# A change to a kernel

A Trainium2 kernel in Tile. Each change is traced through the code before it is run; then its result is given, and at the end why.

## The inputs

From the reference program:

~~~python
D_MODEL = 1024
BATCH = 1
SEQ = 256
DEPTH = 2
CHUNK = 64
D_MIX = D_MODEL
POOL_WINDOWS = (2, 4, 8, 16)
N_POOL_GROUPS = len(POOL_WINDOWS)
D_POOL = D_MIX // 4
POOL_GC = D_POOL // N_POOL_GROUPS
D_SGU = D_MIX // 2
SGU_HEADS = 4
SGU_HD = D_SGU // SGU_HEADS
SGU_BLOCK = 128
D_CONV = D_MIX - D_POOL - D_SGU
CONV_W = 3
D_IN = D_POOL + 2 * D_SGU + 3 * D_CONV
SPLITS = (D_POOL, D_POOL + D_SGU, D_POOL + 2 * D_SGU, D_POOL + 2 * D_SGU + D_CONV, D_POOL + 2 * D_SGU + 2 * D_CONV)
D_FF = (7 * D_MODEL) // 2
N_EXPERTS = 8
TOP_K = 2
N_DENSE = (DEPTH + 1) // 2
N_MOE = DEPTH // 2
EPS = 1e-6
kernel_name = "hybrid_pool_sgu_shortconv_moe"
_drawn_inputs = setup_inputs
def setup_inputs(seed: int = 0) -> dict:
    key = jax.random.key(seed)
    ks = jax.random.split(key, 24)
    def nrm(k, shape, scale):
        return jax.random.normal(k, shape, jnp.float32) * scale
    return {
        "x": nrm(ks[0], (BATCH, SEQ, D_MODEL), 1.0),
        "norm1_g": 1.0 + nrm(ks[1], (DEPTH, D_MODEL), 0.05),
        "w_in": nrm(ks[2], (DEPTH, D_MODEL, D_IN), D_MODEL ** -0.5),
        "pool_w": nrm(ks[3], (DEPTH, N_POOL_GROUPS, POOL_GC, POOL_GC), POOL_GC ** -0.5),
        "pool_scale": 1.0 + nrm(ks[4], (DEPTH, D_POOL), 0.1),
        "sgu_ln_g": 1.0 + nrm(ks[5], (DEPTH, D_SGU), 0.05),
        "sgu_ln_b": nrm(ks[6], (DEPTH, D_SGU), 0.02),
        "sgu_w": nrm(ks[7], (DEPTH, SGU_HEADS, SGU_BLOCK, SGU_BLOCK), SGU_BLOCK ** -0.5),
        "sgu_b": 1.0 + nrm(ks[8], (DEPTH, SGU_HEADS, SGU_BLOCK), 0.05),
        "conv_w": nrm(ks[9], (DEPTH, CONV_W, D_CONV), CONV_W ** -0.5),
        "group_g": 1.0 + nrm(ks[10], (DEPTH, D_MIX), 0.05),
        "w_out": nrm(ks[11], (DEPTH, D_MIX, D_MODEL), D_MIX ** -0.5),
        "norm2_g": 1.0 + nrm(ks[12], (DEPTH, D_MODEL), 0.05),
        "ffn_w_gate": nrm(ks[13], (N_DENSE, D_MODEL, D_FF), D_MODEL ** -0.5),
        "ffn_w_up": nrm(ks[14], (N_DENSE, D_MODEL, D_FF), D_MODEL ** -0.5),
        "ffn_w_down": nrm(ks[15], (N_DENSE, D_FF, D_MODEL), D_FF ** -0.5),
        "router_w": nrm(ks[16], (N_MOE, D_MODEL, N_EXPERTS), D_MODEL ** -0.5),
        "router_b": nrm(ks[17], (N_MOE, N_EXPERTS), 0.01),
        "moe_w_gate": nrm(ks[18], (N_MOE, N_EXPERTS, D_MODEL, D_FF), D_MODEL ** -0.5),
        "moe_w_up": nrm(ks[19], (N_MOE, N_EXPERTS, D_MODEL, D_FF), D_MODEL ** -0.5),
        "moe_w_down": nrm(ks[20], (N_MOE, N_EXPERTS, D_FF, D_MODEL), D_FF ** -0.5),
        "final_g": 1.0 + nrm(ks[21], (D_MODEL,), 0.05),
    }
def setup_inputs(seed=0):
    import zlib
    import numpy as np
    out = dict(_drawn_inputs(seed))
    spreads = {}
    factors = {'sgu_ln_b': 3.386, 'router_b': 4.577}
    for name, (base, spread) in spreads.items():
        noise = np.random.default_rng([zlib.crc32(name.encode()), seed]).standard_normal(out[name].shape)
        drawn = base * np.exp(spread * noise) if base else spread * noise
        out[name] = __import__('jax').numpy.asarray(drawn.astype(out[name].dtype))
    for name, factor in factors.items():
        out[name] = (out[name] * factor).astype(out[name].dtype)
    return out
~~~

## The kernel

This version passes the check below. Parts that the changes do not touch are left out, as marked.

~~~python
from contextlib import ExitStack
import concourse.bass as bass
import concourse.tile as tile
from concourse import mybir
from concourse._compat import with_exitstack
F32 = mybir.dt.float32
F32R = mybir.dt.float32r
BF16 = mybir.dt.bfloat16
I32 = mybir.dt.int32
AF = mybir.ActivationFunctionType
ALU = mybir.AluOpType
AX = mybir.AxisListType
PSUM = bass.MemoryType.PSUM
P = 128
D = 1024
T = 256
NB = T // P
KD = D // P
FF = 3584
NPAN = FF // 512
NE = 8
EPS = 1e-6
PAD = 16
OFF = 1000.0
NEG = -3.0e38
C_PS, C_CW, C_GA, C_GC, C_SB, C_RW = 0, 4, 16, 20, 24, 32
# ... lines 27 to 39 stand in the diff
    mxs = ExitStack()
    mx = mxs.enter_context(tc.tile_pool(name="mx", bufs=1))
    ps = ctx.enter_context(tc.tile_pool(name="ps", bufs=4, space=PSUM))
    def bank(tag, name):
        return ps.tile([P, 512], F32, tag=tag, name=name)
    order = []
    def add_mixer(l):
        order.extend(w_in[l * 8 + i] for i in range(8))
# ... lines 48 to 62 stand in the diff
        for kind, e, n in steps:
            src = {"G": g, "U": u, "D": d}[kind]
            order.extend(src[(e * NPAN + n) * 2 + i] for i in range(2))
    dense_steps, moe_steps = panel_steps(1), panel_steps(NE)
    add_mixer(0)
    add_ffn(dense_steps, w_gate, w_up, w_down)
    add_mixer(1)
    moe0 = 2 * len(order)
    add_ffn(moe_steps, m_gate, m_up, m_down)
# ... lines 72 to 91 stand in the diff
    def w_conv(j, eng=None):
        while pos[1] < min(j, 2 * NW):
# ... lines 94 to 114 stand in the diff
            w_conv(i + NWC)
        h, lo = conv.pop(i)
        return (h.rearrange("p (k n) -> p k n", k=k), lo.rearrange("p (k n) -> p k n", k=k))
    def group(k, n):
        first = pos[2]
        w_conv(first + NWC)
        return [piece(k, True) for _ in range(n)]
    def release(chain, n=NWC):
        with ExitStack() as st:
            for ins in chain:
                st.enter_context(tc.issue_after(ins.ins))
            w_conv(min(pos[2] + NWC, pos[1] + n))
    def mm3(o, xh, xl, wh, wl, start, stop):
        nc.tensor.matmul(o, xh, wh, start=start, stop=False)
        nc.tensor.matmul(o, xl, wh, start=False, stop=False)
        nc.tensor.matmul(o, xh, wl, start=False, stop=stop)
    xs = cst.tile([P, NB, D], F32, name="xs")
    con = cst.tile([P, N_CON], F32, name="con")
    par = cst.tile([P, C_WS], F32, name="par")
    rcnt = mx.tile([P, 2, T], F32, name="rcnt")
    wsT = mx.tile([P, 2, 4, P], F32, name="wsT")
    nc.sync.dma_start(xs[:, 0, :512], x[:P, :512])
    nc.scalar.dma_start(con[:, :P], consts[:, :P])
    nc.scalar.dma_start(par, params[:, :C_WS])
    w_dma(1, lambda: nc.sync.dma_start(xs[:, 0, 512:], x[:P, 512:]))
    nc.sync.dma_start(xs[:, 1], x[P:])
    w_dma(2)
    w_dma(4)
    nc.sync.dma_start(wsT, params[:, C_WS:].rearrange("p (l h i) -> p l h i", l=2, h=4))
    nc.sync.dma_start(con[:, P:], consts[:, P:K_RC])
    nc.sync.dma_start(rcnt, consts[:, K_RC:].rearrange("p (c t) -> p c t", c=2))
    def load_rows(l, eng):
        lnr = mx.tile([P, D], F32, tag="lnr", name=f"lnr{l}")
        eng.dma_start(lnr, rows[l].partition_broadcast(P))
        gbr = mx.tile([P, 512], F32, tag="gbr", name=f"gbr{l}")
        eng.dma_start(gbr, rows_s[l].partition_broadcast(P))
        return lnr, gbr
# ... lines 152 to 157 stand in the diff
    mhalf = cst.tile([P, 2], F32, name="mhalf")
    nc.vector.memset(mhalf, -0.5)
    nc.scalar.copy(mhalf[:, 1:2], mhalf[:, 0:1])
    ones_b = cst.tile([P, P], BF16, name="ones_b")
    nc.vector.memset(ones_b, 1.0)
    tri_b = cst.tile([P, P], BF16, name="tri_b")
    rwg = cst.tile([P, KD, NE], F32, name="rwg")
    def load_rest():
        nc.vector.tensor_copy(tri_b, con[:, K_TRI:K_TRI + P])
        nc.gpsimd.memset(wsT[64:, :, :, :64], 0.0)
        nc.vector.tensor_tensor(scg, par[:, C_PS:C_PS + 4], par[:, C_GA:C_GA + 4], op=ALU.mult)
        nc.vector.tensor_tensor(rwg, par[:, C_RW:C_RW + 64].rearrange("p (k e) -> p k e", k=KD),
                                par[:, C_N2 + 8:C_N2 + 16].unsqueeze(2).to_broadcast([P, KD, NE]), op=ALU.mult)
# ... lines 171 to 176 left out
    rb_t = cst.tile([P, NE], F32, name="rb_t")
    nc.gpsimd.dma_start(rb_t, rb.partition_broadcast(P))
    scg = cst.tile([P, 4], F32, name="scg")
    apad = mx.tile([P, 2, PAD + T], F32, name="apad")
    nc.gpsimd.memset(apad[:, :, :PAD], 0.0)
    s_t = mx.tile([P, 2, PAD + T], F32, name="s_t")
    nc.gpsimd.memset(s_t[:, :, :PAD], 0.0)
    t_t = mx.tile([P, 2, PAD + T], F32, name="t_t")
    nc.gpsimd.memset(t_t[:, :, :PAD], 0.0)
# ... lines 186 to 192 stand in the diff
        return (r, i) if ins else r
    last_junk = []
    def stats(b, nm, ins=False):
        junk = t2(f"junk{nm}{b}", BF16)
        last_junk[:] = [junk]
        ss = [col(f"ss{nm}{b}{i}") for i in range(2)]
        for i in range(2):
            q = slice(i * 512, (i + 1) * 512)
            nc.scalar.activation(junk, xs[:, b, q], AF.Square, scale=1.0 / 32.0, accum_out=ss[i])
        tot = col(f"tot{nm}{b}")
        nc.vector.scalar_tensor_tensor(tot, ss[0], EPS, ss[1], op0=ALU.add, op1=ALU.add)
        if ins:
            return (tot, *rstd_of(tot, f"rs{nm}{b}", True))
        return tot, rstd_of(tot, f"rs{nm}{b}")
    def transpose4(src, i, nm, tag="mm"):
        pt = bank(tag, f"tr{nm}")
        for c in range(4):
            nc.tensor.transpose(pt[:, c * P:(c + 1) * P], src[:, (i * 4 + c) * P:(i * 4 + c + 1) * P], ident)
        return pt
    def split(hi, lo, pt):
        return (nc.scalar.copy(hi, pt),
                nc.vector.tensor_tensor(lo, pt, hi.bitcast(F32), op=ALU.subtract))
    def big(name, dt=F32R):
        return sb.tile([P, KD, T], dt, tag="big", name=name, bufs=4)
# ... lines 217 to 228 left out
    def token_products(acc, hT, lT, groups, between=None):
        k0 = 0
        for gi, n in enumerate(groups):
            ws = group(2, n) if n > 1 else [piece(2)]
            for b in range(NB):
                tk = slice(b * P, (b + 1) * P)
                for j in range(2 * n):
                    kk = k0 + j
                    wh, wl = ws[j // 2]
# ... lines 238 to 241 left out
    def channel_products(acc, hT, lT):
        for c in range(2):
            wh, wl = piece(8)
# ... lines 245 to 260 left out
    def mixer(l, hT, lT, tots, rss, after):
        def token_panel(nm, tag):
            acc = [bank(tag, f"{nm}{l}{b}") for b in range(NB)]
            token_products(acc, hT, lT, (3, 1) if nm == "v" else (1, 1, 1, 1))
            return acc
        def channel_panel(nm, tag="mm"):
# ... lines 267 to 272 left out
        pv = token_panel("v", "dn")
# ... lines 274 to 289 left out
        pu = token_panel("u", "mm")
        us = []
# ... lines 292 to 346 left out
        for b in range(NB):
            pt = transpose4(ybs[b], 0, f"yb{l}{b}", "dn").rearrange("p (c t) -> p c t", c=4)
# ... lines 349 to 352 left out
        py = bank("dn", f"py{l}").rearrange("p (c t) -> p c t", c=2)
# ... lines 354 to 383 left out
        def project(acc, b, k, w, first, last):
            wh, wl = w
            tk = slice(b * P, (b + 1) * P)
            for n in range(2):
                q = slice(n * 512, (n + 1) * 512)
                mm3(acc[b][n], yT[:, k, tk], yTl[:, k, tk], wh[:, 0, q], wl[:, 0, q], first, last)
        def project_out(acc, b, r):
            for n in range(2):
                q = slice(n * 512, (n + 1) * 512)
                nc.vector.scalar_tensor_tensor(xs[:, b, q], acc[b][n], r[b], xs[:, b, q], op0=ALU.mult, op1=ALU.add)
        def accs(tag, nm):
            return [[bank(tag, f"o{nm}{l}{b}{n}") for n in range(2)] for b in range(NB)]
        ab = accs("dn", "b")
# ... lines 397 to 403 left out
        rc_s = group_rstd(sqc, "c")
        aa = accs("mm", "a")
        w = piece(1)
        for b in range(NB):
            project(aa, b, 0, w, True, False)
# ... lines 409 to 415 stand in the diff
            project(aa, b, 1, ws[0], False, True)
            with tc.high_priority():
                project_out(aa, b, ra_s)
            project(ac, b, 6, ws[1], True, False)
            project(ac, b, 7, ws[2], False, True)
# ... lines 421 to 425 left out
            elif b == 0:
                release(ch, 1)
    def dense_ffn(hT, lT, rss, after):
        gact, hTs, acc = {}, {}, {}
# ... lines 430 to 432 left out
        for kind, e, n in dense_steps:
            last = n == NPAN - 1
            if kind == "G" and n == 0:
                pp = [bank("mm", f"G0{b}") for b in range(NB)]
                token_products(pp, hT, lT, (3, 1))
                gs = []
                for b in range(NB):
                    gt = t2(f"sg0{b}")
# ... lines 441 to 443 left out
            elif kind == "G":
                for i in range(2):
                    pp = channel_products(bank("mm", f"G{n}{i}"), hT, lT)
                    gt = t2(f"sg{n}{i}")
# ... lines 448 to 450 left out
            elif kind == "U":
                for i in range(2):
                    pp = channel_products(bank("mm", f"U{n}{i}"), hT, lT)
                    if n == 0:
                        pt = bank("mm", f"gT{i}")
# ... lines 456 to 459 left out
                        gt = t2(f"sgT{i}")
                        nc.vector.tensor_tensor(v(gt), v(pt), rB, op=ALU.mult)
                    else:
                        gt = gact.pop((n, i))
                        nc.gpsimd.tensor_tensor(v(gt), v(gt), rB, op=ALU.mult)
                    nc.vector.tensor_tensor(gt, gt, pp, op=ALU.mult)
                    hh, hl = t2(f"hh{n}{i}", F32R), t2(f"hl{n}{i}", F32R)
                    split(hh, hl, gt)
                    hTs[n, i] = (v(hh), v(hl))
            else:
                if n == 0:
                    for b in range(NB):
                        for i in range(2):
                            acc[b, i] = bank("dn", f"dn{b}{i}")
                k0 = 0
                for g in (1, 3) if last else (1, 1, 1, 1):
                    ws = group(1, g) if g > 1 else [piece(1)]
                    for b in range(NB):
                        tk = slice(b * P, (b + 1) * P)
                        for j, (wh, wl) in enumerate(ws):
                            hh, hl = hTs[n, (k0 + j) // 2]
                            c = (k0 + j) % 2
                            for i in range(2):
                                q = slice(i * 512, (i + 1) * 512)
                                mm3(acc[b, i], hh[:, c, tk], hl[:, c, tk], wh[:, 0, q], wl[:, 0, q],
                                    n == 0 and k0 + j == 0, last and k0 + j == 3)
                        if last and k0 > 0:
                            with tc.high_priority():
                                for i in range(2):
                                    q = slice(i * 512, (i + 1) * 512)
# ... lines 490 to 497 stand in the diff
    selb = cst.tile([P, NB, NE], BF16, name="selb")
    rsx = cst.tile([P, NB, 2], F32R, name="rsx")
    last_pow = []
    def route_block(b, xh, xl):
        pts = [transpose4(xs[:, b], i, f"r{b}{i}") for i in range(2)]
        xT = []
        for i in range(2):
            t = t2(f"rT{b}{i}")
            if i == 0:
                nc.scalar.copy(t, pts[i])
            else:
                nc.vector.tensor_copy(t, pts[i])
            xT.append(t.rearrange("p (c t) -> p c t", c=4))
        _, rs, pw = stats(b, "r", True)
        plt = bank("mm", f"plt{b}")
        for k in range(KD):
            nc.tensor.matmul(plt[:NE, :P], rwg[:, k], xT[k // 4][:, k % 4], start=k == 0, stop=k == KD - 1)
        lt = sb.tile([NE, P], F32, tag="lt", name=f"lt{b}")
        nc.vector.tensor_copy(lt, plt[:NE, :P])
        plb = bank("mm", f"plb{b}")
        nc.tensor.transpose(plb[:, :NE], lt, ident[:NE, :NE])
        nc.vector.scalar_tensor_tensor(lg[:, b], plb[:, :NE], rs, rb_t, op0=ALU.mult, op1=ALU.add)
        li = lg[:, b].unsqueeze(1).to_broadcast([P, NE, NE])
        lj = lg[:, b].unsqueeze(2).to_broadcast([P, NE, NE])
        gt = sb.tile([P, NE, NE], F32, tag="r64", name=f"r_gt{b}", bufs=2)
        eq = sb.tile([P, NE, NE], F32, tag="r64", name=f"r_eq{b}", bufs=2)
        nc.vector.tensor_tensor(gt, li, lj, op=ALU.is_gt)
        nc.vector.tensor_tensor(eq, li, lj, op=ALU.is_equal)
        nc.vector.tensor_tensor(eq, eq, tri8, op=ALU.mult)
        nc.vector.tensor_tensor(gt, gt, eq, op=ALU.add)
        nc.vector.tensor_reduce(rank[:, b].unsqueeze(2), gt, axis=AX.X, op=ALU.add)
        v = nc.vector.tensor_scalar(selb[:, b], rank[:, b], 1.5, None, op0=ALU.is_lt)
        last_pow[:] = [pw]
        a = nc.scalar.copy(xh[:, b], xs[:, b])
        with tc.issue_after(pw.ins):
            nc.gpsimd.tensor_tensor(xl[:, b], xs[:, b], xh[:, b].bitcast(F32), op=ALU.subtract)
        nc.vector.tensor_copy(rsx[:, b, 0:1], rs)
        nc.vector.tensor_tensor(rsx[:, b, 1:2], rs, rsx[:, b, 0:1].bitcast(F32), op=ALU.subtract)
        return a, v
    def keep_warm(n):
        pw = bank("dn", "warm")
        for _ in range(n):
            nc.tensor.matmul(pw, ones_b, last_junk[0], start=True, stop=True)
    def route_slots():
        pr = bank("mm", "prank")
        nc.tensor.matmul(pr[:, 0:8], tri_b, selb[:, 0], start=True, stop=True)
        nc.tensor.matmul(pr[:, 8:16], ones_b, selb[:, 0], start=True, stop=False)
# ... lines 545 to 552 stand in the diff
            return cst.tile([P, NB, NE], F32, name=name)
        def s1(name):
            return cst.tile([P, NB, 1], F32, name=name)
        tmp, hot = s8("r_tmp"), [s8("r_o0"), s8("r_o1")]
        mx = [s1("r_m0"), s1("r_m1")]
        for r in range(2):
            nc.vector.tensor_scalar(hot[r], rank, float(r), None, op0=ALU.is_equal)
            nc.vector.tensor_tensor(tmp, hot[r], lg, op=ALU.mult)
            nc.vector.tensor_reduce(mx[r], tmp, axis=AX.X, op=ALU.add)
        ex, den, p1, p2 = s1("r_ex"), s1("r_den"), s1("r_p1"), s1("r_p2")
        nc.vector.tensor_tensor(ex, mx[1], mx[0], op=ALU.subtract)
        nc.scalar.activation(ex, ex, AF.Exp)
# ... lines 565 to 596 stand in the diff
            for b in range(NB):
                r = S[:, b].rearrange("p j t -> p (j t)")
# ... lines 599 to 718 stand in the diff
        for b in range(NB):
            t = t2(f"xf{nm}{b}")
            nc.gpsimd.tensor_tensor(t, xs[:, b, q[0]], fin_row[0], op=ALU.mult)
            xg.append(t)
        junk = [t2(f"fj{nm}{i}", BF16) for i in range(2)]
        ss = [[col(f"fs{nm}{b}{i}") for i in range(2)] for b in range(NB)]
        for i in range(2):
            for b in range(NB):
                nc.scalar.activation(junk[i], xs[:, b, q[i]], AF.Square, scale=1.0 / 32.0, accum_out=ss[b][i])
        rs = []
        for b in range(NB):
            tot = col(f"ft{nm}{b}")
            nc.vector.scalar_tensor_tensor(tot, ss[b][0], EPS, ss[b][1], op0=ALU.add, op1=ALU.add)
            rs.append(rstd_of(tot, f"fr{nm}{b}"))
        for b in range(NB):
            o = [t2(f"o{nm}{b}{i}") for i in range(2)]
            nc.scalar.activation(o[0], xg[b], AF.Copy, scale=rs[b])
            nc.vector.scalar_tensor_tensor(o[1], xs[:, b, q[1]], rs[b], fin_row[1], op0=ALU.mult, op1=ALU.mult)
            for i in range(2):
                (nc.scalar if i else nc.sync).dma_start(out[b * P:(b + 1) * P, q[i]], o[i])
# ... lines 739 to 761 stand in the diff
                    return res
                for n in range(NPAN):
                    pp = []
                    for wsrc in (m_gate, m_up):
                        pq = bank("mm", f"vp{e}{n}")
                        pp.append(pq)
                        for kh in range(2):
                            ws = conv3(wsrc[(e * NPAN + n) * 2 + kh], 2)
# ... lines 770 to 779 stand in the diff
                    split(hh, hl, pt)
                    for kb in range(2):
                        halves = e == NE - 1 and n == NPAN - 1
                        ws = conv3(m_down[(e * NPAN + n) * 2 + kb], 2 if halves else 1)
                        for j in range(4):
                            kk, i = (j, kb) if halves else (kb * 2 + j // 2, j % 2)
# ... lines 786 to 792 stand in the diff
        st = {}
        def after(b):
            with tc.high_priority():
                ch = scaled_T(b, nm, c0, hT, lT)
# ... lines 797 to 801 left out
    hT, lT, st, after = entry("a", C_N1)
# ... lines 803 to 809 left out
    hT, lT, st, _ = nxt
    nxt = entry("c", C_N1 + 8)
    dense_ffn(hT, lT, of(st, 1), nxt[3])
    hT, lT, st, _ = nxt
    xh = sb.tile([P, NB, D], F32R, tag="big", name="xh", bufs=4)
    xl = sb.tile([P, NB, D], F32R, tag="big", name="xl", bufs=4)
# ... lines 816 to 820 left out
    with tc.high_priority():
        pr = route_slots()
# ... lines 823 to 827 left out
def kernel(**inputs):
# ... lines 829 to 833 left out
    def up_blocks(w):
        n, _, c = w.shape
        a = w.reshape(n, 2, 4, P, c // 512, 512).transpose(0, 4, 1, 3, 2, 5)
        return cc(a).reshape(-1, P, 2048)
    def down_blocks(w):
        n, r, _ = w.shape
# ... lines 840 to 844 left out
    parts = []
    for l in range(2):
        w = wi[l]
        parts += [up_blocks(w[None, :, 768:1280]), up_blocks(w[None, :, 256:768])]
        parts += [col_blocks(w[:, s:s + 256]) for s in (0, 1536, 1792, 1280)]
    par = np.zeros((P, N_PAR), np.float32)
    for l in range(2):
        for c in range(2):
            q = slice(c * P, (c + 1) * P)
# ... lines 854 to 858 left out
        par[:, C_SB + l * 4:C_SB + l * 4 + 4] = f["sgu_b"][l].T
    for c0, nm in ((C_N1, "norm1_g"), (C_N2, "norm2_g")):
        par[:, c0:c0 + 16] = f[nm].reshape(2, KD, P).transpose(2, 0, 1).reshape(P, 16)
    par[:, C_RW:C_RW + 64] = f["router_w"][0].reshape(KD, P, NE).transpose(1, 0, 2).reshape(P, 64)
    par[:, C_WS:] = f["sgu_w"].transpose(3, 0, 1, 2).reshape(P, -1)
    con = np.zeros((P, N_CON + 2 * T), np.float32)
    con[:, K_ID:K_ID + P] = np.eye(P)
# ... lines 866 to 871 stand in the diff
            con[h * 64:(h + 1) * 64, K_RC + c * T:K_RC + (c + 1) * T] = 1.0 / np.minimum(np.arange(T) + 1, win)
    ff_gate, ff_up = (np.concatenate([col_blocks(f[n][0, :, c:c + 256]) for c in range(0, FF, 256)])
                      for n in ("ffn_w_gate", "ffn_w_up"))
    ff_gate[:2] = up_blocks(f["ffn_w_gate"][:, :, :512])
    m_down = down_blocks(f["moe_w_down"][0])
    m_down[-2:] = cc(f["moe_w_down"][0, -1, -512:].reshape(4, P, 2, 512).transpose(2, 1, 0, 3)).reshape(2, P, 2048)
    arrays = {
        "x": f["x"].reshape(T, D),
        "rows": np.stack([np.concatenate([f["sgu_ln_g"][l], f["sgu_ln_b"][l]]) for l in range(2)]
# ... lines 881 to 883 left out
        "consts": con,
        "pool_w": f["pool_w"],
        "rb": f["router_b"][0],
        "w_in": np.concatenate(parts),
# ... lines 888 to 897 left out
    args = [nc.dram_tensor(k, v.shape, mybir.dt.from_np(v.dtype), kind="ExternalInput").ap()
            for k, v in arrays.items()]
    args.append(nc.dram_tensor("out_0_dram", (T, D), F32, kind="ExternalOutput").ap())
# ... lines 901 to 904 left out
~~~

## The check

Each version is built for the chip and then run in the instruction-level simulator with its race detector on. The run must end, and the outputs must be finite and agree with the reference within bounds. A version can fail by a data race, a semaphore race, a deadlock, NaN or inf, wrong values, a read of memory that it has not written, or a refusal by the build. The simulator fills memory that was never written with NaN and refuses most reads of bytes that still belong to an earlier tile. Tile gives a tile its slot at its first write; tiles of one tag take their slots in the order in which the code first writes them, while other ready work may be reordered; a deadlock over slots is found when the kernel is built.

## Change 1, to the kernel above

~~~diff
--- before.py
+++ after.py
@@ -27,13 +27,13 @@
 C_N1, C_N2 = 96, 112
 C_WS = 128
 N_PAR = C_WS + 2 * 4 * P
-K_ID, K_IO, K_TRI, K_T8, K_RC = 0, P, 2 * P, 3 * P, 3 * P + 64
+K_ID, K_IO, K_TRI, K_T8, K_SW, K_RC = 0, P, 2 * P, 3 * P, 3 * P + 64, 4 * P + 64
 N_CON = K_RC
 @with_exitstack
 def trunk_kernel(ctx, tc, x, rows, rows_s, params, consts, pool_w, rb,
                  w_in, w_out, w_gate, w_up, w_down, m_gate, m_up, m_down, out):
     nc = tc.nc
-    NRAW, NWC, NXT = 11, 4, 3
+    NRAW, NWC, NWH = 7, 5, 8
     cst = ctx.enter_context(tc.tile_pool(name="cst", bufs=1))
     wp = ctx.enter_context(tc.tile_pool(name="wp", bufs=2))
     sb = ctx.enter_context(tc.tile_pool(name="sb", bufs=2))
@@ -48,15 +48,19 @@
         order.extend(w_out[l * 4 + i] for i in (1, 2, 0, 3))
     def panel_steps(n_exp):
         steps = []
-        flat = [(e, n) for e in range(n_exp) for n in range(NPAN)]
+        if n_exp == 1:
+            flat = [(0, n) for n in range(NPAN)]
+        else:
+            flat = [(2 * p + j, n) for p in range(n_exp // 2) for n in range(NPAN) for j in range(2)]
         for i, (e, n) in enumerate(flat):
             last = i == len(flat) - 1
             steps.append(("G", e, n))
-            if not last and i > 0:
+            if n_exp == 1 and not last and i > 0:
                 steps.append(("D",) + flat[i - 1])
             steps.append(("U", e, n))
+            if i > 0 and (last or n_exp > 1):
+                steps.append(("D",) + flat[i - 1])
             if last:
-                steps.append(("D",) + flat[i - 1])
                 steps.append(("D", e, n))
         return steps
     def add_ffn(steps, g, u, d):
@@ -72,20 +76,30 @@
     NW = len(order)
     extra = []
     HALF = (0, 2 * NW - 1)
-    raws, conv, pos = {}, {}, [0, 0, 0]
+    raws, conv, pos, slots = {}, {}, [0, 0, 0], {}
+    def raw_tag(i):
+        if extra:
+            j = i - extra[1]
+            if j < 2:
+                return "xo", 2
+            if (j - 2) % (NRAW + 1) == 0 and i < NW - 10:
+                return "rx", 1
+        return "raw", NRAW
     def w_dma(j, between=None):
         while pos[0] < min(j, NW):
             i = pos[0]
-            raws.pop(i - NRAW - NXT - 4, None)
-            if extra and (i < extra[1] + NXT or (i - extra[1] - NXT) % (NRAW + NXT - 1) >= NRAW):
-                t = extra[0].tile([P, 2048], F32, tag="raw2", name=f"raw{i}", bufs=NXT)
-            else:
-                t = wp.tile([P, 2048], F32, tag="raw", name=f"raw{i}", bufs=NRAW)
+            tag, bufs = raw_tag(i)
+            held = slots.setdefault(tag, [])
+            if len(held) >= bufs and 2 * (held[-bufs] + 1) > pos[1]:
+                return
+            held.append(i)
+            pool = wp if tag == "raw" else extra[0]
+            t = pool.tile([P, 2048], F32, tag=tag, name=f"raw{i}", bufs=bufs)
             parts = 2 if i == 0 else 4 if i == NW - 1 else 1
-            for j in range(parts):
-                q = slice(j * 2048 // parts, (j + 1) * 2048 // parts)
+            for j2 in range(parts):
+                q = slice(j2 * 2048 // parts, (j2 + 1) * 2048 // parts)
                 nc.sync.dma_start(t[:, q], order[i][:, q])
-                if between and j == 0:
+                if between and j2 == 0:
                     between()
             raws[i] = t
             pos[0] += 1
@@ -94,21 +108,23 @@
             i = pos[1]
             w_dma(i // 2 + 1)
             r = raws[i // 2][:, (i % 2) * 1024:(i % 2 + 1) * 1024]
-            h = wp.tile([P, 1024], F32R, tag="wh", name=f"wh{i}", bufs=NWC)
+            h = wp.tile([P, 1024], F32R, tag="wh", name=f"wh{i}", bufs=NWH)
             lo = wp.tile([P, 1024], F32R, tag="wl", name=f"wl{i}", bufs=NWC)
             for q in [slice(0, 512), slice(512, 1024)] if i in HALF else [slice(0, 1024)]:
                 nc.scalar.copy(h[:, q], r[:, q])
             e = eng or nc.vector
-            cut = 704 if i >= 2 * NW - 4 else 704 if moe0 <= i < moe0 + 24 else 1024
+            cut = 704 if i >= 2 * NW - 4 else 1024
             e.tensor_tensor(lo[:, :cut], r[:, :cut], h[:, :cut].bitcast(F32), op=ALU.subtract)
             if cut < 1024:
                 nc.gpsimd.tensor_tensor(lo[:, cut:], r[:, cut:], h[:, cut:].bitcast(F32), op=ALU.subtract)
             conv[i] = (h, lo)
             pos[1] += 1
+            if i % 2:
+                del raws[i // 2], r
     def piece(k, hold=False):
         i = pos[2]
         pos[2] += 1
-        w_dma(i // 2 + NRAW + (NXT if extra else 0))
+        w_dma(NW)
         if hold:
             assert i < pos[1]
         else:
@@ -152,6 +168,7 @@
     mix_rows = [load_rows(0, nc.sync)]
     ident = con[:, K_ID:K_ID + P]
     iotam = con[:, K_IO:K_IO + P]
+    swap = con[:, K_SW:K_SW + P]
     tri8 = con[:, K_T8:K_T8 + 64].rearrange("p (j i) -> p j i", j=8)
     ones = mx.tile([P, P], F32, name="ones")
     nc.vector.memset(ones, 1.0)
@@ -186,7 +203,7 @@
     def col(name):
         return sb.tile([P, 1], F32, tag="col", name=name, bufs=24)
     def t2(name, dt=F32):
-        return sb.tile([P, 512], dt, tag="t2", name=name, bufs=6)
+        return sb.tile([P, 512], dt, tag="t2", name=name, bufs=10)
     def rstd_of(ms, name, ins=False):
         r = col(name)
         i = nc.gpsimd.tensor_tensor(r, ms, mhalf[:, :1], op=ALU.pow)
@@ -409,7 +426,7 @@
         if l == 1:
             mxs.close()
             extra[:] = [ctx.enter_context(tc.tile_pool(name="wx", bufs=1)), pos[0]]
-            w_dma(pos[2] // 2 + NRAW + NXT)
+            w_dma(NW)
         ws = group(1, 3)
         ac = accs("dn", "c")
         for b in range(NB):
@@ -490,8 +507,12 @@
                                     nc.vector.tensor_tensor(xs[:, b, q], acc[b, i], xs[:, b, q], op=ALU.add)
                             release(after(b))
                     k0 += g
-    posm = cst.tile([P, NB, NE], F32, name="posm")
-    comb = cst.tile([P, NB, NE], F32, name="comb")
+    posm = cst.tile([P, NB, NE, 2], F32, name="posm")
+    combx = cst.tile([P, NB, NE, 2], F32R, name="combx")
+    light = cst.tile([P, NE], F32, name="light")
+    heavy = cst.tile([P, NE], F32, name="heavy")
+    nlight = cst.tile([P, NE], F32, name="nlight")
+    cnti = cst.tile([P, NE], I32, name="cnti")
     cmax = cst.tile([P, 1], I32, name="cmax")
     lg = cst.tile([P, NB, NE], F32, name="lg")
     rank = cst.tile([P, NB, NE], F32, name="rank")
@@ -545,8 +566,11 @@
         nc.tensor.matmul(pr[:, 8:16], tri_b, selb[:, 1], start=False, stop=True)
         nc.tensor.matmul(pr[:, 16:24], ones_b, selb[:, 0], start=True, stop=False)
         nc.tensor.matmul(pr[:, 16:24], ones_b, selb[:, 1], start=False, stop=True)
-        nc.vector.scalar_tensor_tensor(posm, selb, -OFF, pr[:, :16].rearrange("p (b e) -> p b e", b=NB),
+        nc.vector.tensor_scalar(light, pr[:, 16:24], 64.5, None, op0=ALU.is_lt)
+        nc.vector.scalar_tensor_tensor(posm[:, :, :, 0], selb, -OFF, pr[:, :16].rearrange("p (b e) -> p b e", b=NB),
                                        op0=ALU.mult, op1=ALU.add)
+        nc.vector.scalar_tensor_tensor(posm[:, :, :, 1], light.unsqueeze(1).to_broadcast([P, NB, NE]), 64.0,
+                                       posm[:, :, :, 0], op0=ALU.mult, op1=ALU.add)
         return pr
     def route_rest(pr):
         def s8(name):
@@ -565,32 +589,45 @@
         nc.vector.tensor_scalar(den, ex, 1.0, None, op0=ALU.add)
         nc.vector.reciprocal(p1, den)
         nc.vector.tensor_tensor(p2, ex, p1, op=ALU.mult)
+        comb = s8("r_comb")
         nc.vector.tensor_tensor(comb, hot[0], p1.to_broadcast([P, NB, NE]), op=ALU.mult)
         nc.vector.tensor_tensor(tmp, hot[1], p2.to_broadcast([P, NB, NE]), op=ALU.mult)
         nc.vector.tensor_tensor(comb, comb, tmp, op=ALU.add)
+        nc.vector.tensor_copy(combx[:, :, :, 0], comb)
+        nc.vector.tensor_tensor(combx[:, :, :, 1], comb, combx[:, :, :, 0].bitcast(F32), op=ALU.subtract)
         cm = cst.tile([P, 1], F32, name="r_cm")
         nc.vector.tensor_reduce(cm, pr[:, 16:24], axis=AX.X, op=ALU.max)
         nc.vector.tensor_copy(cmax, cm)
-    def one_hot(p, iot, nm):
+    def one_hot(p, nm):
         S = sb.tile([P, NB, 2, P], F32R, tag="S", name=f"S{nm}{p}", bufs=1)
-        for b in range(NB):
-            for j in range(2):
-                e = 2 * p + j
-                nc.vector.tensor_scalar(S[:, b, j], iot, posm[:, b, e:e + 1], None, op0=ALU.is_equal)
+        io = iotam.rearrange("p (h t) -> p h t", h=2).unsqueeze(1).to_broadcast([P, 2, 2, 64])
+        for b in range(NB):
+            nc.vector.tensor_tensor(S[:, b].rearrange("p j (h t) -> p j h t", h=2), io,
+                                    posm[:, b, 2 * p:2 * p + 2].unsqueeze(3).to_broadcast([P, 2, 2, 64]),
+                                    op=ALU.is_equal)
         return S
-    def one_hot_T(S, j, nm):
-        ST = sb.tile([P, NB, P], F32R, tag="ST", name=f"ST{nm}", bufs=3)
+    def one_hot_T(S, e, nm):
+        j = e % 2
+        ST = sb.tile([P, NB, P], F32R, tag="ST", name=f"ST{nm}", bufs=4)
         pst = bank("mm", f"pst{nm}")
         for b in range(NB):
             nc.tensor.transpose(pst[:, b * P:(b + 1) * P], S[:, b, j].bitcast(F32), ident)
         for b in range(NB):
             nc.tensor.matmul(pst[:, T:T + 2], S[:, b, j], rsx[:, b], start=b == 0, stop=b == 1)
+        for b in range(NB):
+            nc.tensor.matmul(pst[:, T + 2:T + 4], S[:, b, j], combx[:, b, e], start=b == 0, stop=b == 1)
         nc.scalar.copy(ST, pst[:, :T].rearrange("p (b t) -> p b t", b=NB))
-        rh, rs = col(f"rh{nm}"), sb.tile([P, 1], F32, tag="rsl", name=f"rsl{nm}", bufs=4)
-        nc.vector.tensor_copy(rh, pst[:, T:T + 1])
-        nc.vector.tensor_tensor(rs, rh, pst[:, T + 1:T + 2], op=ALU.add)
-        return ST, rs
-    def gather(S, xh, xl, i, xts, nm, tag="mm"):
+        pv = pst[:, T:T + 4].rearrange("p (s h) -> p s h", h=2)
+        rh = sb.tile([P, 2], F32, tag="rh", name=f"rh{nm}", bufs=2)
+        rs = sb.tile([P, 2], F32, tag="rsl", name=f"rsl{nm}", bufs=4)
+        nc.vector.tensor_copy(rh, pv[:, :, 0])
+        nc.vector.tensor_tensor(rs, rh, pv[:, :, 1], op=ALU.add)
+        et = sb.tile([P, P], F32, tag="et", name=f"et{nm}", bufs=1)
+        nc.vector.scalar_tensor_tensor(et, swap, light[:, e:e + 1], ident, op0=ALU.mult, op1=ALU.add)
+        E = sb.tile([P, P], F32, tag="E", name=f"E{nm}", bufs=4)
+        nc.vector.tensor_scalar(E, et, rs[:, :1], None, op0=ALU.mult)
+        return ST, rs, E
+    def gather(S, xh, xl, i, X, nm, tag="mm"):
         px = bank(tag, f"px{nm}{i}").rearrange("p (c j t) -> p c j t", c=2, j=2)
         for c in range(2):
             q = slice((i * 2 + c) * P, (i * 2 + c + 1) * P)
@@ -599,120 +636,173 @@
                 o = px[:, c].rearrange("p j t -> p (j t)")
                 nc.tensor.matmul(o, xh[:, b, q], r, start=b == 0, stop=False)
                 nc.tensor.matmul(o, xl[:, b, q], r, start=False, stop=b == 1)
-        jobs = [(c, j) for j in range(2) for c in range(2)]
-        for c, j in jobs:
+        for c in range(2):
             g = par[:, C_N2 + 8 + i * 2 + c:C_N2 + 9 + i * 2 + c]
-            nc.scalar.activation(xts[j][:, 0, i * 2 + c], px[:, c, j], AF.Copy, scale=g)
-        for c, j in jobs:
+            nc.scalar.activation(X[0][:, i * 2 + c], px[:, c], AF.Copy, scale=g)
+        for c in range(2):
             g = par[:, C_N2 + 8 + i * 2 + c:C_N2 + 9 + i * 2 + c]
-            nc.vector.scalar_tensor_tensor(xts[j][:, 1, i * 2 + c], px[:, c, j], g,
-                                           xts[j][:, 0, i * 2 + c].bitcast(F32), op0=ALU.mult, op1=ALU.subtract)
-    def xt_tile(e, nm):
-        if e % 3 == 2:
-            return extra[0].tile([P, 2, KD, P], F32R, tag="raw2", name=f"xt{nm}{e}", bufs=NXT)
-        return sb.tile([P, 2, KD, P], F32R, tag="big", name=f"xt{nm}{e}", bufs=4)
-    def y_split(acc, i, nm):
+            nc.vector.scalar_tensor_tensor(X[1][:, i * 2 + c], px[:, c], g,
+                                           X[0][:, i * 2 + c].bitcast(F32), op0=ALU.mult, op1=ALU.subtract)
+    def fold(X, e):
+        q = (slice(None), slice(None), e % 2, slice(64, P))
+        nc.scalar.activation(X[0][q], X[0][q].bitcast(F32), AF.Copy, scale=heavy[:, e:e + 1])
+        nc.vector.scalar_tensor_tensor(X[0][q], X[1][q].bitcast(F32), light[:, e:e + 1], X[0][q].bitcast(F32),
+                                       op0=ALU.mult, op1=ALU.add)
+    def x_tiles(p, nm):
+        if p % 2 and nm == "e":
+            return [extra[0].tile([P, KD, 2, P], F32R, tag="xo", name=f"x{nm}{p}{i}", bufs=2) for i in range(2)]
+        return [sb.tile([P, KD, 2, P], F32R, tag="big", name=f"x{nm}{p}{i}", bufs=4) for i in range(2)]
+    def y_split(acc, rs, i, nm):
         yh, yl = t2(f"yh{nm}{i}", F32R), t2(f"yl{nm}{i}", F32R)
-        split(yh, yl, acc)
+        nc.scalar.activation(yh, acc, AF.Copy, scale=rs[:, 1:2])
+        nc.vector.scalar_tensor_tensor(yl, acc, rs[:, 1:2], yh.bitcast(F32), op0=ALU.mult, op1=ALU.subtract)
         return yh, yl
-    def scatter(e, y, i, ST, nm):
+    def scatter(ys, i, nm):
         q = slice(i * 512, (i + 1) * 512)
         for b in range(NB):
             po = bank("mm", f"po{nm}{b}{i}")
-            nc.tensor.matmul(po, ST[:, b], y[0], start=True, stop=False)
-            nc.tensor.matmul(po, ST[:, b], y[1], start=False, stop=True)
-            nc.vector.scalar_tensor_tensor(xs[:, b, q], po, comb[:, b, e:e + 1], xs[:, b, q],
-                                           op0=ALU.mult, op1=ALU.add)
+            for m, (ST, y) in enumerate(ys):
+                nc.tensor.matmul(po, ST[:, b], y[0], start=m == 0, stop=False)
+                nc.tensor.matmul(po, ST[:, b], y[1], start=False, stop=m == len(ys) - 1)
+            nc.vector.tensor_tensor(xs[:, b, q], po, xs[:, b, q], op=ALU.add)
     fin_row = []
     def moe(xh, xl, pr):
-        gact, hs, hTs, acc, ye = {}, {}, {}, {}, {}
-        xt, ST, rs, Sp = {}, {}, {}, {}
-        def trans(e, n):
-            pt = transpose4(hs.pop((e, n)), 0, f"e{e}{n}")
+        gs, us, hTs, acc = {}, {}, {}, {}
+        X, ST, rs, E, Sp, cnt = {}, {}, {}, {}, {}, {}
+        def turn(e, n):
+            g, u = gs.pop((e, n)), us.pop((e, n))
+            pg, pu = bank("mm", f"gt{e}{n}"), bank("mm", f"ut{e}{n}")
+            for src, o in ((g, pg), (u, pu)):
+                for c in range(4):
+                    q = slice(c * P, (c + 1) * P)
+                    nc.tensor.matmul(o[:, q], src[:, q], E[e], start=True, stop=True)
+            sg, ht = t2(f"esg{e}{n}"), t2(f"eh{e}{n}")
+            nc.scalar.activation(sg, pg, AF.Silu)
+            nc.vector.tensor_tensor(ht, pu, sg, op=ALU.mult)
             hh = t2(f"ehh{e}{n}", F32R).rearrange("p (c t) -> p c t", c=4)
             hl = t2(f"ehl{e}{n}", F32R).rearrange("p (c t) -> p c t", c=4)
-            split(hh, hl, pt.rearrange("p (c t) -> p c t", c=4))
+            h = ht.rearrange("p (c t) -> p c t", c=4)
+            split(hh, hl, h)
+            nc.vector.scalar_tensor_tensor(hh[:, :, 64:], hh[:, :, 64:].bitcast(F32), nlight[:, e:e + 1], h[:, :, 64:],
+                                           op0=ALU.mult, op1=ALU.add)
             hTs[e, n] = (hh, hl)
         def begin(p):
-            Sp[p] = one_hot(p, iotam, "e")
+            Sp[p] = one_hot(p, "e")
+            X[p] = x_tiles(p, "e")
+        def chunks(p, i):
+            gather(Sp[p], xh, xl, i, X[p], f"e{p}", "mm" if p else "dn")
+        def rest(p):
             for e in (2 * p, 2 * p + 1):
-                xt[e] = xt_tile(e, "e")
-        def chunks(p, i):
-            gather(Sp[p], xh, xl, i, (xt[2 * p], xt[2 * p + 1]), f"e{p}", "mm" if p else "dn")
-        def rest(p):
-            for j in range(2):
-                ST[2 * p + j], rs[2 * p + j] = one_hot_T(Sp[p], j, f"e{p}{j}")
+                ST[e], rs[e], E[e] = one_hot_T(Sp[p], e, f"e{e}")
+        def both(e, i):
+            return lambda: [(ST[m], y_split(acc[m][i], rs[m], i, f"e{m}")) for m in (e, e + 1)]
+        def early(ys):
+            r = ys()
+            return lambda: r
+        def third(e, todo):
+            with tc.If(cnt[e] > 64):
+                for o, a, w in todo:
+                    nc.tensor.matmul(o, a, w, start=False, stop=False)
+        mm = nc.tensor.matmul
         with tc.high_priority():
             begin(0)
             for i in range(4):
                 chunks(0, i)
+            nc.vector.tensor_scalar(heavy, light, -1.0, 1.0, op0=ALU.mult, op1=ALU.add)
+            nc.vector.tensor_copy(cnti, pr[:, 16:24])
+            for e in range(2):
+                fold(X[0], e)
+        nc.vector.tensor_scalar(nlight, light, -1.0, None, op0=ALU.mult)
+        for e in range(NE):
+            cnt[e] = nc.values_load(cnti[0:1, e:e + 1], engines=[mybir.EngineType.PE], min_val=0, max_val=T)
         prev = None
+        ready = []
         for kind, e, n in moe_steps:
+            p, j = e // 2, e % 2
             final = e == NE - 1 and n == NPAN - 1
             if kind in "GU":
                 pp = bank("mm", f"{kind}e{e}{n}")
+                todo = []
                 for kh in range(4):
                     wh, wl = piece(2)
                     for k in range(2):
-                        kk = kh * 2 + k
-                        mm3(pp, xt[e][:, 0, kk], xt[e][:, 1, kk], wh[:, k], wl[:, k], kk == 0, kk == KD - 1)
-                    if kh == 1 and prev is None:
+                        mm(pp, X[p][0][:, kh * 2 + k, j], wh[:, k], start=kh + k == 0, stop=False)
+                        todo.append((pp, X[p][1][:, kh * 2 + k, j], wh[:, k]))
+                    for k in range(1 if kh == 3 else 2):
+                        mm(pp, X[p][0][:, kh * 2 + k, j], wl[:, k], start=False, stop=False)
+                    if kh == 1:
+                        if kind == "G" and prev is not None:
+                            turn(*prev)
+                        if ready:
+                            (i, ys), more = ready[0], ready[1:]
+                            scatter(ys(), i, f"e{e}")
+                            ready = [(i2, early(y2)) for i2, y2 in more]
+                third(e, todo)
+                mm(pp, X[p][0][:, KD - 1, j], wl[:, 1], start=False, stop=True)
+                t = t2(f"e{kind}{e}{n}")
+                nc.scalar.copy(t, pp)
+                if kind == "G":
+                    gs[e, n] = t
+                    if j == 1 and p + 1 < NE // 2 and n >= 1:
+                        if n == 1:
+                            begin(p + 1)
+                        elif n < 6:
+                            chunks(p + 1, n - 2)
+                        else:
+                            for e2 in (e + 1, e + 2):
+                                fold(X[p + 1], e2)
+                            rest(p + 1)
+                    if e == NE - 1 and n == 4:
+                        fin = extra[0].tile([P, D], F32, tag="rx", name="fin", bufs=1)
+                        nc.scalar.dma_start(fin, rows[2].partition_broadcast(P))
+                        fin_row[:] = [fin[:, :512], fin[:, 512:]]
+                else:
+                    us[e, n] = t
+                    if e == 0 and n == 0:
+                        route_rest(pr)
                         rest(0)
-                    if kh == 1 and kind == "G" and prev is not None:
-                        trans(*prev)
-                if kind == "G" and e == NE - 2 and n == 3:
-                    fin = extra[0].tile([P, D], F32, tag="raw2", name="fin", bufs=NXT)
-                    nc.scalar.dma_start(fin, rows[2].partition_broadcast(P))
-                    fin_row[:] = [fin[:, :512], fin[:, 512:]]
-                if kind == "G" and e == 0 and n == 4:
-                    route_rest(pr)
-                if kind == "G":
-                    gt = t2(f"esg{e}{n}")
-                    nc.scalar.activation(gt, pp, AF.Silu, scale=rs[e])
-                    gact[e, n] = gt
-                    if e % 2 == 1 and e + 1 < NE and n >= 1:
-                        p = (e + 1) // 2
-                        if n == 1:
-                            begin(p)
-                        elif n < 6:
-                            chunks(p, n - 2)
-                        else:
-                            rest(p)
-                    if n == 1 and e > 0:
-                        for i in range(2):
-                            scatter(e - 1, ye.pop((e - 1, i)), i, ST[e - 1], f"e{e - 1}")
-                else:
-                    ht = t2(f"eh{e}{n}")
-                    nc.vector.scalar_tensor_tensor(ht, pp, rs[e], gact.pop((e, n)), op0=ALU.mult, op1=ALU.mult)
-                    hs[e, n] = ht
                     prev = (e, n)
                 continue
             if n == 0:
                 acc[e] = [bank("dn", f"edn{e}{i}") for i in range(2)]
-            if final:
-                trans(e, n)
             hh, hl = hTs.pop((e, n))
             if final:
-                ys = []
                 for i in range(2):
-                    for j in range(2):
+                    todo = []
+                    for j2 in range(2):
                         wh, wl = piece(2)
                         for k in range(2):
-                            kk = j * 2 + k
-                            mm3(acc[e][i], hh[:, kk], hl[:, kk], wh[:, k], wl[:, k], False, kk == 3)
-                    ys.append(y_split(acc[e][i], i, f"e{e}"))
-                for i in range(2):
-                    scatter(e, ys[i], i, ST[e], f"e{e}")
+                            kk = j2 * 2 + k
+                            mm(acc[e][i], hh[:, kk], wh[:, k], start=False, stop=False)
+                            todo.append((acc[e][i], hl[:, kk], wh[:, k]))
+                        for k in range(2 - j2):
+                            mm(acc[e][i], hh[:, j2 * 2 + k], wl[:, k], start=False, stop=False)
+                    third(e, todo)
+                    mm(acc[e][i], hh[:, 3], wl[:, 1], start=False, stop=True)
+                    ready.append((i, [(ST[e], y_split(acc[e][i], rs[e], i, f"e{e}"))]))
+                for i, ys in ready:
+                    scatter(ys, i, "l")
                 continue
+            todo = []
             for kk in range(4):
                 wh, wl = piece(1)
                 for i in range(2):
                     q = slice(i * 512, (i + 1) * 512)
-                    mm3(acc[e][i], hh[:, kk], hl[:, kk], wh[:, 0, q], wl[:, 0, q],
-                        n == 0 and kk == 0, n == NPAN - 1 and kk == 3)
-            if n == NPAN - 1:
+                    mm(acc[e][i], hh[:, kk], wh[:, 0, q], start=n == 0 and kk == 0, stop=False)
+                    todo.append((acc[e][i], hl[:, kk], wh[:, 0, q]))
+                if kk < 3:
+                    for i in range(2):
+                        mm(acc[e][i], hh[:, kk], wl[:, 0, i * 512:(i + 1) * 512], start=False, stop=False)
+                if kk == 1 and e == NE - 2 and n == NPAN - 1:
+                    turn(*prev)
+            third(e, todo)
+            for i in range(2):
+                mm(acc[e][i], hh[:, 3], wl[:, 0, i * 512:(i + 1) * 512], start=False, stop=n == NPAN - 1)
+            if n == NPAN - 1 and j == 1:
+                ready = [(0, early(both(e - 1, 0))), (1, both(e - 1, 1))]
+            elif n == NPAN - 1 and e == NE - 2:
                 for i in range(2):
-                    ye[e, i] = y_split(acc[e][i], i, f"e{e}")
+                    scatter([(ST[e], y_split(acc[e][i], rs[e], i, f"e{e}"))], i, f"e{e}")
     def finish(nm):
         q = [slice(i * 512, (i + 1) * 512) for i in range(2)]
         xg = []
@@ -739,23 +829,21 @@
     def overflow(xh, xl):
         cm = nc.values_load(cmax[0:1, 0:1], min_val=0, max_val=T)
         with tc.If(cm > P):
-            iot2 = cst.tile([P, P], F32, name="iot2")
-            nc.vector.tensor_scalar(iot2, iotam, float(P), None, op0=ALU.add)
+            nc.vector.tensor_scalar(posm, posm, -float(P), None, op0=ALU.add)
             for e in range(NE):
                 if e % 2 == 0:
-                    S = one_hot(e // 2, iot2, "v")
-                    xts = [xt_tile(e + j, "v") for j in range(2)]
+                    S = one_hot(e // 2, "v")
+                    X = x_tiles(e // 2, "v")
                     for i in range(4):
-                        gather(S, xh, xl, i, xts, f"v{e}")
-                xt = xts[e % 2]
-                ST, rs = one_hot_T(S, e % 2, f"v{e}")
+                        gather(S, xh, xl, i, X, f"v{e}")
+                ST, rs, _ = one_hot_T(S, e, f"v{e}")
                 acc = [bank("dn", f"vdn{e}{i}") for i in range(2)]
                 def conv3(src, k):
                     r = wp.tile([P, 2048], F32, tag="raw", name="vraw", bufs=NRAW)
                     nc.sync.dma_start(r, src)
                     res = []
                     for i in range(2):
-                        h = wp.tile([P, 1024], F32R, tag="wh", name="vwh", bufs=NWC)
+                        h = wp.tile([P, 1024], F32R, tag="wh", name="vwh", bufs=NWH)
                         lo = wp.tile([P, 1024], F32R, tag="wl", name="vwl", bufs=NWC)
                         split(h, lo, r[:, i * 1024:(i + 1) * 1024])
                         res.append((h.rearrange("p (k n) -> p k n", k=k), lo.rearrange("p (k n) -> p k n", k=k)))
@@ -770,10 +858,10 @@
                             for k in range(4):
                                 kk = kh * 4 + k
                                 h, lo = ws[k // 2]
-                                mm3(pq, xt[:, 0, kk], xt[:, 1, kk], h[:, k % 2], lo[:, k % 2], kk == 0, kk == KD - 1)
+                                mm3(pq, X[0][:, kk, e % 2], X[1][:, kk, e % 2], h[:, k % 2], lo[:, k % 2], kk == 0, kk == KD - 1)
                     gt, ht = t2(f"vsg{e}{n}"), t2(f"vh{e}{n}")
-                    nc.scalar.activation(gt, pp[0], AF.Silu, scale=rs)
-                    nc.vector.scalar_tensor_tensor(ht, pp[1], rs, gt, op0=ALU.mult, op1=ALU.mult)
+                    nc.scalar.activation(gt, pp[0], AF.Silu, scale=rs[:, :1])
+                    nc.vector.scalar_tensor_tensor(ht, pp[1], rs[:, :1], gt, op0=ALU.mult, op1=ALU.mult)
                     pt = transpose4(ht, 0, f"v{e}{n}").rearrange("p (c t) -> p c t", c=4)
                     hh = t2(f"vhh{e}{n}", F32R).rearrange("p (c t) -> p c t", c=4)
                     hl = t2(f"vhl{e}{n}", F32R).rearrange("p (c t) -> p c t", c=4)
@@ -786,7 +874,7 @@
                             h, lo = (t[:, j % 2] if halves else t[:, 0, i * 512:(i + 1) * 512] for t in ws[j // 2])
                             mm3(acc[i], hh[:, kk], hl[:, kk], h, lo, n == 0 and kk == 0, n == NPAN - 1 and kk == 3)
                 for i in range(2):
-                    scatter(e, y_split(acc[i], i, f"v{e}"), i, ST, f"v{e}")
+                    scatter([(ST, y_split(acc[i], rs, i, f"v{e}"))], i, f"v{e}")
             finish("v")
     def entry(nm, c0):
         hT, lT = big(f"hT{nm}"), big(f"lT{nm}")
@@ -866,6 +954,7 @@
     con[:, K_IO:K_IO + P] = np.arange(P) - OFF
     con[:, K_T8:K_T8 + 64] = np.tril(np.ones((8, 8)), -1).reshape(1, 64)
     con[:, K_TRI:K_TRI + P] = np.triu(np.ones((P, P)), 1)
+    con[:, K_SW:K_SW + P] = np.roll(np.eye(P), 64, axis=1)
     for c in range(2):
         for h in range(2):
             win = 2 ** (1 + c * 2 + h)
~~~

### Trace

1. The diff in order, facts only.
   - Constants: `K_SW` adds a 128-column block; `NRAW, NWC, NWH = 7, 5, 8`; `NXT` goes.
   - `panel_steps`: MoE now interleaves two experts per panel.
   - `raw_tag`/`w_dma`: after `extra` is set, raws go to `xo` (2 slots), `rx` (1 slot) or `raw` (7 slots). `slots` records holders.
   - `w_conv`: `wh` has 8 buffers, `wl` 5; the raw is dropped after its odd half.
   - `t2` grows from 6 to 10.
   - `posm` becomes [P,2,8,2]; `combx`, `light`, `heavy`, `nlight` and `cnti` are new.
   - `one_hot` builds two halves; `one_hot_T` adds combine columns and the matrix `E`.
   - `fold`, `turn`, `third` and paired `scatter` are new; `fin` now uses tag `rx`.
   - `overflow` shifts `posm` by 128 and uses the new shapes.

2. Slot numbering. `one_hot` compares `iotam` halves (`arange - OFF`) with `posm[..., 0]` for slots 0 to 63 and `posm[..., 1]` for slots 64 to 127. For a light expert (count at most 64) the second value is position + 64 - 1000, so every token appears in both halves. An unselected token has a value of 0 or more against iota of at most -873, so no match. Heavy: both values are equal, so slots 0 to 127. Shapes: `io` [P,1,2,64] broadcast to [P,2,2,64]; `posm[:, b, 2p:2p+2]` [P,2,2] with a broadcast last dim. They agree.

3. Does folding keep the product? For light, `fold` makes the upper half of `X[0]` equal 0·hi + lo. The `wh` and `wl` products give hi·w below and lo·w above. `E` is (ident + swap)·rs, and `turn` contracts over slots, so both halves get the full sum. The skipped third product is in `tc.If(cnt[e] > 64)`, the exact complement of `is_lt` 64.5. For down, `hh` upper becomes -1·hh + h, the low part; the scatter adds both slots through `ST`. Arithmetic closes.

4. Bits and banks in `third`. The guarded matmuls carry `start=False, stop=False`, sit between a `start=True` matmul and a final `stop=True` one, and write the same bank. The Trainium skill states on its PSUM page that such a matmul adds where the written bit is set. In `one_hot_T`, the transposes, the `T:T+2` group and the `T+2:T+4` group share a bank but run one after another in disjoint columns; clearing bits of finished columns leaves their data. Closed.

5. Space. `raw` loses 4×8 KiB; `wh` gains 16, `wl` 4, `t2` 8, `ST` 0.5, `E` 2, `et` 0.5 KiB, plus `swap` at 0.5. The `wx` pool stays at 24 KiB (`xo` 16, `rx` 8). The sum is about level or lower, so no refusal shows here.

6. `xo` slots. Two raws hold them first, then `x_tiles` for p = 1 and p = 3. The raws are `extra[1]` and the next, early MoE panels, converted long before `begin(1)` at e = 1, n = 1. The p = 3 tiles start at e = 5, n = 1, after p = 1's last G and U. The `big` tiles of p = 2 start at e = 3, after p = 0's last use. Closed.

7. The `rx` slot. Raws with `(j - 2) % (NRAW + 1) == 0 and i < NW - 10` use it with one buffer, and so does `fin`, written at `if e == NE - 1 and n == 4` in a G step. Question: does any `rx` raw come after `fin` in code order? NW = 12 + 42 + 12 + 336 = 402, since a mixer has 8 + 4 raws, dense 21 steps of 2, and MoE 56·3 steps of 2. MoE starts at raw 66.

8. Position of `fin`. (7,4) has flat index 42 + 4·2 + 1 = 51. Steps before its G: 3·51 - 1 = 152, so its raws are 66 + 304 = 370 and 371. After its four `piece(2)` calls 372 raws are consumed, 30 before the end. Check from the other side: U, D, three for (6,5), three for (7,5), three for (6,6), four for (7,6) make 15 steps, 30 raws. The counts agree.

9. How far has `w_dma` run there? The last piece is 743; `w_conv(i + NWC)` brings `pos[1]` to about 748, so raws through 373 are converted. `w_dma` stops when `2 * (held[-bufs] + 1) > pos[1]`; with 7 `raw` slots and 1 `rx` slot, the window is at most about eight unconverted raws. So `pos[0]` is at most about 382, and raws from 382 on are allocated after `fin`.

10. Is one of 382 to 391 an `rx` raw? That is ten consecutive indices with period 8, so at least one qualifies whatever `extra[1]` is. An estimate: at `extra[:] =` the w_out pieces are near 129, `pos[1]` near 133, so `extra[1]` is about 73; `rx` raws are 75, 83, …, 379, 387. Raw 379 precedes `fin`; raw 387 is below 392 and follows it. The exact residue depends on left-out lines, but does not change the answer.

11. Can the guard in `w_dma` prevent it? `slots["rx"]` lists raws only; `fin` is taken straight from `extra[0].tile`, never recorded. When raw 379 is converted, raw 387 is allowed and allocates `rx` behind `fin`.

12. When does `fin` release? Its readers are `fin_row[0]` and `fin_row[1]` in `finish`, which multiply `xs` after the last scatter. The last scatter needs the down products of e = 6 and 7, hence raw 387 and everything behind it. Raw 387 is about the fifteenth raw from the end, so it feeds one of those products. The wait is: raw 387 waits for the `fin` slot, `fin` waits for `finish`, `finish` waits for raw 387. The first-write order within the tag is code order, so no schedule swaps the two.

13. Could `finish` read `fin` earlier? Its `gpsimd.tensor_tensor(t, xs[:, b, q[0]], fin_row[0])` depends on `xs` written by every earlier `scatter` of that half of `xs`, and `o[1]` reads `fin_row[1]` with the final `rs`. That stays after the weights.

14. Other places. `cnt` loads read `cnti` written before them from `pr[:, 16:24]`. `combx` is filled by `route_rest` before `rest(0)` at U of (0,0). E[0] is first used by `turn(0,0)` in G of (1,0), after that. Those orders hold.

15. Weighing: the arithmetic looks sound, but the single `rx` slot is needed by a weight tile after `fin` has taken it until the end. This cycle does not depend on timing and should be found while the kernel is built, as a deadlock over slots.

Verdict before the run: it deadlocks (chance of passing: 8 in 100).

### Result

The version deadlocked.

~~~text
DeadlockException: Deadlock detected!
Tile raw387_13038 (needed by I-13039, InstDMACopy from kernel.py::101) is waiting for a slot of tag 'rx' of pool 'wx' (bufs=1); all of that tag's slots are held by fin_12875.
Tile raw395_13261 (needed by I-13262, InstDMACopy from kernel.py::101) is waiting for a slot of tag 'raw' of pool 'wp' (bufs=7); all of that tag's slots are held by raw388_13056, raw389_13085, raw390_13103, raw391_13131, raw392_13168, raw393_13198, raw394_13216.
If the tiles on a line above must be live at the same time, raise bufs= for their tag or give some of them another tag.
  line 990, in kernel: with tile.TileContext(nc) as tc:
~~~

## Trying a fix

Steps 10 to 12 found this fault. The line for tag 'rx' of pool 'wx' (bufs=1) has raw387_13038 waiting behind fin_12875; raw395_13261 on 'raw' only backs up behind it. 387 passes `i < NW - 10`, which is 392. Weight tiles must leave `rx` before `fin` takes it.

~~~diff
--- before.py
+++ after.py
@@ -83,5 +83,5 @@
             if j < 2:
                 return "xo", 2
-            if (j - 2) % (NRAW + 1) == 0 and i < NW - 10:
+            if (j - 2) % (NRAW + 1) == 0 and i < NW - 20:
                 return "rx", 1
         return "raw", NRAW
~~~

The bound becomes 382, so raw 379 is the last weight tile in `rx` and comes before `fin`; its slot frees once it is converted. Raw 387 moves to `raw`, where the guard asks only that raw 380, seven holders back, be converted. No space is added. The remaining risk is a fault the deadlock hid: the t2 slots in the last panels, the guarded products in `third`, the overflow path or the final values. The counts there appear to close. Chance of passing: 80 in 100.

The patched version passed the check.

The run confirms that raw 387 alone waited for `rx` behind `fin`: with the bound at 382 the build finishes and the values agree; nothing was run on a chip. The patch cures the fault, since no weight tile follows `fin` in that tag. It gives up one slot of look-ahead after raw 379. It does not make the guard aware of `fin`: `NW - 20` is tied to `e == NE - 1 and n == 4` and to how far `w_dma` has run there. Recording `fin` in `slots` would not be enough on its own: `w_dma` takes the weights in order, so it would stop at raw 387 unless `raw_tag` also sent that raw to another tag.

## Why change 1 failed

The deciding rule, that tiles of one tag are first written in the order in which the code writes them, is stated with the check. With one slot, a tile placed later in the code waits for the whole life of the one before it.

Before the change, `fin` shared tag `raw2` with streamed weights too, and weights also followed it, but `bufs=NXT` gave that tag three slots. While `fin` kept one, the others could still turn over.

On a chip. The build stops while the instructions are being ordered, so no program exists and nothing reaches a chip.

The trace in hindsight. The forecast was right, and by the real cause. Steps 7 to 12 decided it. NW = 402, the 30 raws left after G of (7,4) and the ten-index argument all recount correctly.

Step 5 is false in one figure: "`ST` 0.5". One more buffer of [P, 2, 128] at 4 bytes is 1 KiB; the total still comes out about level.

Step 10's "about 73" for `extra[1]` rested on left-out lines. The colliding raw agrees with it modulo 8, and the step's conclusion did not depend on it. The deadlock did not test the arithmetic of steps 2 to 4. The patched version shares those lines and passed, which supports them for the inputs and branches that the check ran.

To carry over. When a change puts a long-lived tile into a one-slot tag shared with streamed tiles, find every streamed tile of the tag that is first written after the long-lived tile, and confirm that there is none, or that no reader of the long-lived tile waits, directly or through other tiles, on one of them. A guard that counts only the streamed tiles does not see the other holder.
